# A change to a kernel

A Trainium2 kernel in Tile for eight cores. Each change is traced through the code before it is run; then its result is given, and at the end why.

## The reference

~~~python
import jax, jax.numpy as jnp
from jax import lax
import numpy as np
D_MODEL = 1024
BATCH = 1
SEQ = 256
DEPTH = 2
CONV_CH = 512
CONV_K = 3
GLA_HEADS = 4
GLA_DK = 64
GLA_DV = 128
GLA_KW = GLA_HEADS * GLA_DK
GLA_VW = GLA_HEADS * GLA_DV
GLA_RANK = 16
GLA_TAU = 16.0
GLA_CHUNK = 64
N_BRANCH = 2
IN_SIZES = (CONV_CH, CONV_CH, CONV_CH, GLA_KW, GLA_KW, GLA_VW, GLA_VW, GLA_RANK, D_MODEL, D_MODEL)
IN_COLS = 3 * CONV_CH + 2 * GLA_KW + 2 * GLA_VW + GLA_RANK + 2 * D_MODEL
D_FF = 2816
N_EXPERTS = 8
TOP_K = 2
D_FF_EXPERT = 3584
N_DENSE = (DEPTH + 1) // 2
N_MOE = DEPTH // 2
EPS = 1e-6
kernel_name = "hybrid_conv_gla_moe_block"
def rmsnorm(x, g):
    xf = x.astype(jnp.float32)
    y = xf * lax.rsqrt(jnp.mean(xf * xf, axis=-1, keepdims=True) + EPS)
    return (y * g.astype(jnp.float32)).astype(x.dtype)
def short_conv(u, w):
    c = u.shape[-1]
    return lax.conv_general_dilated(u, w.astype(u.dtype)[:, None, :], window_strides=(1,),
                                    padding=[(CONV_K - 1, 0)],
                                    dimension_numbers=("NWC", "WIO", "NWC"),
                                    feature_group_count=c)
def gla(q, k, v, log_a):
    bn, t, h, dk = q.shape
    dv = v.shape[-1]
    L = GLA_CHUNK
    n = t // L
    def to_chunks(z):
        return z.astype(jnp.float32).reshape(bn, n, L, h, z.shape[-1]).transpose(1, 0, 3, 2, 4)
    qc, kc, vc, gc = (to_chunks(z) for z in (q * (dk ** -0.5), k, v, log_a))
    causal = jnp.tril(jnp.ones((L, L), dtype=bool))
    def step(S, inp):
        q_, k_, v_, g_ = inp
        b = jnp.cumsum(g_, axis=-2)
        o_inter = jnp.einsum("bhlk,bhkv->bhlv", q_ * jnp.exp(b), S)
        diff = b[:, :, :, None, :] - b[:, :, None, :, :]
        decay = jnp.exp(jnp.where(causal[:, :, None], diff, -jnp.inf))
        scores = jnp.einsum("bhik,bhjk,bhijk->bhij", q_, k_, decay)
        o = o_inter + jnp.einsum("bhij,bhjv->bhiv", scores, v_)
        b_last = b[:, :, -1:, :]
        S = jnp.exp(b_last[:, :, 0, :])[..., None] * S + jnp.einsum(
            "bhjk,bhjv->bhkv", k_ * jnp.exp(b_last - b), v_)
        return S, o
    S0 = jnp.zeros((bn, h, dk, dv), jnp.float32)
    _, o = lax.scan(step, S0, (qc, kc, vc, gc))
    return o.transpose(1, 0, 3, 2, 4).reshape(bn, t, h, dv)
def token_mixer(hn, w_in, w_a2, b_a, conv_w, gla_norm_g, w_branch, w_out):
    bn, t, _ = hn.shape
    p = hn @ w_in
    idx, acc = [], 0
    for s in IN_SIZES[:-1]:
        acc += s
        idx.append(acc)
    xc, gb_c, gc_c, q, k, v, g_out, a_low, gate_a, gate_b = jnp.split(p, idx, axis=-1)
    y_a = gb_c * short_conv(gc_c * xc, conv_w)
    log_a = jax.nn.log_sigmoid((a_low @ w_a2 + b_a).astype(jnp.float32)) / GLA_TAU
    o = gla(q.reshape(bn, t, GLA_HEADS, GLA_DK), k.reshape(bn, t, GLA_HEADS, GLA_DK),
            v.reshape(bn, t, GLA_HEADS, GLA_DV), log_a.reshape(bn, t, GLA_HEADS, GLA_DK))
    o = rmsnorm(o, gla_norm_g).astype(hn.dtype).reshape(bn, t, GLA_VW)
    y_b = o * jax.nn.silu(g_out)
    ya_d = y_a @ w_branch[0]
    yb_d = y_b @ w_branch[1]
    merged = jax.nn.sigmoid(gate_a) * ya_d + jax.nn.sigmoid(gate_b) * yb_d
    return merged @ w_out
def swiglu(h, w_gate, w_up, w_down):
    return (jax.nn.silu(h @ w_gate) * (h @ w_up)) @ w_down
def moe(h, w_router, w_gate, w_up, w_down):
    logits = (h @ w_router).astype(jnp.float32)
    top_l, top_i = lax.top_k(logits, TOP_K)
    top_w = jax.nn.softmax(top_l, axis=-1)
    gates = jnp.sum(jax.nn.one_hot(top_i, N_EXPERTS, dtype=jnp.float32) * top_w[..., None],
                    axis=-2).astype(h.dtype)
    y = jnp.zeros_like(h)
    for e in range(N_EXPERTS):
        y = y + gates[..., e:e + 1] * swiglu(h, w_gate[e], w_up[e], w_down[e])
    return y
def setup_float32(seed: int = 0) -> dict:
    key = jax.random.key(0)
    ks = jax.random.split(key, 24)
    f32 = jnp.float32
    def nrm(k, shape, fan_in):
        return jax.random.normal(k, shape, f32) * (fan_in ** -0.5)
    def gain(k, shape):
        return 1.0 + 0.02 * jax.random.normal(k, shape, f32)
    return {
        "x": jax.random.normal(ks[0], (BATCH, SEQ, D_MODEL), f32),
        "ln1_g": gain(ks[1], (DEPTH, D_MODEL)),
        "w_in": nrm(ks[2], (DEPTH, D_MODEL, IN_COLS), D_MODEL),
        "w_a2": nrm(ks[3], (DEPTH, GLA_RANK, GLA_KW), GLA_RANK),
        "b_a": 0.1 * jax.random.normal(ks[4], (DEPTH, GLA_KW), f32),
        "conv_w": nrm(ks[5], (DEPTH, CONV_K, CONV_CH), CONV_K),
        "gla_norm_g": gain(ks[6], (DEPTH, GLA_DV)),
        "w_branch": nrm(ks[7], (DEPTH, N_BRANCH, CONV_CH, D_MODEL), CONV_CH),
        "w_out": nrm(ks[8], (DEPTH, D_MODEL, D_MODEL), D_MODEL),
        "ln2_g": gain(ks[9], (DEPTH, D_MODEL)),
        "ffn_w_gate": nrm(ks[10], (N_DENSE, D_MODEL, D_FF), D_MODEL),
        "ffn_w_up": nrm(ks[11], (N_DENSE, D_MODEL, D_FF), D_MODEL),
        "ffn_w_down": nrm(ks[12], (N_DENSE, D_FF, D_MODEL), D_FF),
        "w_router": nrm(ks[13], (N_MOE, D_MODEL, N_EXPERTS), D_MODEL),
        "moe_w_gate": nrm(ks[14], (N_MOE, N_EXPERTS, D_MODEL, D_FF_EXPERT), D_MODEL),
        "moe_w_up": nrm(ks[15], (N_MOE, N_EXPERTS, D_MODEL, D_FF_EXPERT), D_MODEL),
        "moe_w_down": nrm(ks[16], (N_MOE, N_EXPERTS, D_FF_EXPERT, D_MODEL), D_FF_EXPERT),
        "final_g": gain(ks[17], (D_MODEL,)),
    }
def reference_float32(x, ln1_g, w_in, w_a2, b_a, conv_w, gla_norm_g, w_branch, w_out, ln2_g,
              ffn_w_gate, ffn_w_up, ffn_w_down, w_router, moe_w_gate, moe_w_up, moe_w_down,
              final_g):
    for l in range(DEPTH):
        x = x + token_mixer(rmsnorm(x, ln1_g[l]), w_in[l], w_a2[l], b_a[l], conv_w[l],
                            gla_norm_g[l], w_branch[l], w_out[l])
        h = rmsnorm(x, ln2_g[l])
        j = l // 2
        if l % 2 == 0:
            x = x + swiglu(h, ffn_w_gate[j], ffn_w_up[j], ffn_w_down[j])
        else:
            x = x + moe(h, w_router[j], moe_w_gate[j], moe_w_up[j], moe_w_down[j])
    return rmsnorm(x, final_g)
_drawn_inputs = setup_float32
def setup_float32(seed=0):
    import zlib
    import numpy as np
    out = dict(_drawn_inputs(seed))
    spreads = {}
    factors = {}
    for name, (base, spread) in spreads.items():
        noise = np.random.default_rng([zlib.crc32(name.encode()), seed]).standard_normal(out[name].shape)
        drawn = base * np.exp(spread * noise) if base else spread * noise
        out[name] = __import__('jax').numpy.asarray(drawn.astype(out[name].dtype))
    for name, factor in factors.items():
        out[name] = (out[name] * factor).astype(out[name].dtype)
    return out
def setup_inputs():
    return {k: jnp.asarray(v).astype(jnp.bfloat16) for k, v in setup_float32(0).items()}
def reference(**inputs):
    out = reference_float32(**{k: v.astype(jnp.float32) for k, v in inputs.items()})
    return jax.tree.map(lambda v: v.astype(jnp.bfloat16), out)
~~~

## The kernel

This version passes the check below.

~~~python
import numpy as np
import concourse.bass as bass
from concourse import mybir
BF = mybir.dt.bfloat16
F32 = mybir.dt.float32
I32 = mybir.dt.int32
AF = mybir.ActivationFunctionType
OP = mybir.AluOpType
AX = mybir.AxisListType
GROUP = [list(range(8))]
ALL8 = ("core_a", "core_b", "hbm")
TP4 = ("core_a", "core_b")
EPS = 1e-6
CLAMP = 1e17
LNEXP = "natural_log_exp_and_others"
SILU = "silu_and_others"
QUEUE_US = 3.2
def input_shard_spec():
    return {
        "w_a2": (None, None, TP4),
        "b_a": (None, TP4),
        "conv_w": (None, None, TP4),
        "w_branch": (None, None, None, ALL8),
        "w_out": (None, None, ALL8),
        "ffn_w_gate": (None, None, ALL8),
        "ffn_w_up": (None, None, ALL8),
        "ffn_w_down": (None, ALL8, None),
        "ln2_g": (None, ALL8),
        "w_router": (None, ALL8, None),
        "moe_w_gate": (None, "hbm", None, TP4),
        "moe_w_up": (None, "hbm", None, TP4),
        "moe_w_down": (None, "hbm", TP4, None),
    }
def kernel(tc, ins, outs):
    import ml_dtypes
    nc = tc.nc
    V, S, T, P = nc.vector, nc.scalar, nc.tensor, nc.gpsimd
    bf = ml_dtypes.bfloat16
    pid = nc.partition_id()
    head = pid // 2
    half = pid % 2
    ident_np = np.eye(128, dtype=np.float32)
    tri_np = np.triu(np.ones((128, 128), np.float32))
    m0_np = np.concatenate([tri_np, np.ones((128, 128), np.float32)], 1)
    sel_np = np.zeros((128, 2, 32), np.float32)
    for p in range(128):
        for t in range(2):
            sel_np[p, t, 2 * (p % 16) + t] = 1.0
    cbf_np = np.concatenate(
        [ident_np, m0_np, np.triu(np.ones((128, 128), np.float32), 1),
         sel_np.reshape(128, 64)], 1).astype(bf)
    d_cbf = nc.inline_tensor(cbf_np, name="c_bf")
    NCB = cbf_np.shape[1]
    from contextlib import ExitStack
    es = ExitStack()
    cst = es.enter_context(tc.sbuf_pool(name="cst", bufs=1))
    wexp = es.enter_context(tc.sbuf_pool(name="wexp", bufs=7))
    cb = cst.tile([128, NCB], BF, name="cb")
    pairf = cst.tile([128, 4, 32], F32, name="pairf")
    pairb = cst.tile([128, 32], F32, name="pairb")
    identb = cb[:, 0:128]
    m0 = cb[:, 128:384]
    tri_s = cb[:, 384:512]
    sel = cb[:, 512:576].rearrange("p (t m) -> p t m", t=2)
    onesb = cst.tile([128, 128], BF, name="onesb")
    onesf = cst.tile([128, 128], F32, name="onesf")
    iota = cst.tile([128, 256], BF, name="iota")
    epst = cst.tile([128, 1], F32, name="epst")
    x_loc = cst.tile([128, 256], F32, name="x_loc")
    emat = cst.tile([128, 1024], BF, name="emat")
    fgb = cst.tile([128, 256], BF, name="fgb")
    V.memset(onesb[:], 1.0)
    V.memset(onesf[:], 1.0)
    V.memset(epst[:], EPS)
    NOSYNC = mybir.DependencyInfo(mybir.DependencyClass.NoSync, mybir.DependencyReason.DATA)
    def act_table(name, after):
        p = S.preload_act_table_set(name)
        tc.add_manual_dep(p.ins, after.ins.name, NOSYNC, reason="table switch behind its last user")
        return p
    class Exchange:
        def __init__(self, outs_):
            self.cm = tc.collective(replica_groups=GROUP, shared_outs=outs_, sems=len(outs_))
            self.cc = self.cm.__enter__()
            self.sems = list(self.cc.sems)
        def post(self, dst, src, **kw):
            sem = self.sems.pop(0)
            kw = kw or dict(repeat="R p f -> S p R f")
            return dst, sem, self.cc.remote_dma_broadcast_einops(dst, src, remote_sem=sem, **kw)
        def wait(self, posted):
            dst, sem, inc = posted
            self.cc.wait_inc(sem, inc, acquire=[dst])
        def send(self, dst, src, **kw):
            self.wait(self.post(dst, src, **kw))
        def close(self):
            self.cm.__exit__(None, None, None)
    wg_v = ins["moe_w_gate"][0].rearrange("e (k p) n -> e p k n", p=128)
    wu_v = ins["moe_w_up"][0].rearrange("e (k p) n -> e p k n", p=128)
    wd_v = ins["moe_w_down"][0].rearrange("e (k p) n -> e p k n", p=128)
    fp = ExitStack()
    fw = fp.enter_context(tc.sbuf_pool(name="fw", bufs=1))
    act = fp.enter_context(tc.sbuf_pool(name="act", bufs=1))
    ps = fp.enter_context(tc.psum_pool(name="ps", bufs=8))
    SYNC = mybir.DependencyInfo(mybir.DependencyClass.Sync, mybir.DependencyReason.DATA)
    issued = []
    def D(out, in_, us, limit=QUEUE_US):
        inst = nc.sync.dma_start(out=out, in_=in_).ins
        tot = us
        for prev, pus in reversed(issued):
            if limit is None:
                break
            if tot + pus > limit:
                tc.add_manual_dep(inst, prev.name, SYNC, reason="bounded load queue")
                break
            tot += pus
        issued.append((inst, us))
    def bank():
        return ps.tile([128, 2, 256], F32, name="bk")
    xt = act.tile([128, 2, 1024], BF, name="xt", tag="ag", bufs=4)
    xv = ins["x"][0].rearrange("(t p) d -> p t d", p=128)
    xl = act.tile([128, 2, 128], BF, name="xl")
    wi0 = fw.tile([128, 8, 656], BF, name="wi0")
    wb0 = fw.tile([128, 8, 128], BF, name="wb0")
    wo0 = fw.tile([128, 8, 128], BF, name="wo0")
    wf = fw.tile([128, 8, 704], BF, name="wf")
    wdn = fw.tile([128, 3, 1024], BF, name="wdn")
    wi1 = fw.tile([128, 8, 656], BF, name="wi1")
    wb1 = fw.tile([128, 8, 128], BF, name="wb1")
    wo1 = fw.tile([128, 8, 128], BF, name="wo1")
    wa2 = fw.tile([16, 2, 2, 64], BF, name="wa2")
    wa2r = fw.tile([16, 2, 64], BF, name="wa2r")
    wrb = fw.tile([128, 8], BF, name="wrb")
    veca = fw.tile([8, 128], BF, name="veca")
    vecb = fw.tile([8, 128], BF, name="vecb")
    vba = fw.tile([2, 128], BF, name="vba")
    vecc = fw.tile([3, 128], BF, name="vecc")
    sf = fw.tile([128, 21], F32, name="sf")
    role = fw.tile([128, 3], F32, name="role")
    V.memset(role[:, 0::2], 1.0)
    V.memset(role[:, 1:2], 0.0)
    def win(l):
        return ins["w_in"][l].rearrange("(k p) n -> p k n", p=128)
    P.dma_start(out=veca[0:8, :], in_=ins["ln1_g"][0].rearrange("(k p) -> k p", p=128))
    P.dma_start(out=identb, in_=d_cbf[:, 0:128])
    D(xt[:, 0, :], xv[:, 0, :], 0.8, None)
    D(xt[:, 1, :], xv[:, 1, :], 0.8, None)
    D(wi0[:, :, 640:656], win(0)[:, :, 3072:3088], 0.45, None)
    S.preload_act_table_set(LNEXP)
    for d in range(2):
        P.dma_start(out=vba[:, d * 64:d * 64 + 64], in_=ins["b_a"][:, :])
    P.dma_start(out=wa2r[:], in_=ins["w_a2"].rearrange("l r n -> r l n"))
    P.dma_start(out=vecb[0:6, :], in_=ins["conv_w"].rearrange("l t c -> (l t) c"))
    P.dma_start(out=vecb[6:8, :], in_=ins["gla_norm_g"][:, :])
    P.dma_start(out=cb[:, 128:NCB], in_=d_cbf[:, 128:NCB])
    P.dma_start(out=vecc[0:2, :], in_=ins["ln2_g"][:, :])
    P.dma_start(out=vecc[2:3, :], in_=ins["ln1_g"][1:2, bass.ds(pid * 128, 128)])
    P.dma_start(out=wrb[:], in_=ins["w_router"][0])
    def load_layer(l, wi, wb, wo, lim):
        w = win(l)
        if l == 1:
            D(wi[:, :, 640:656], w[:, :, 3072:3088], 0.45, lim)
        for c in range(2):
            D(wi[:, :, c * 64:c * 64 + 64],
              w[:, :, bass.ds(head * 64 + half * (head * 64 - 512 - 192 * c) + (1536 + 256 * c), 64)], 0.73, lim)
        for dst, off in ((256, head * 128 + half * -2560 + 2560), (128, head * 128 + half * -1536 + 2048)):
            for k in range(0, 8, 4):
                D(wi[:, k:k + 4, dst:dst + 128], w[:, k:k + 4, bass.ds(off, 128)], 0.73, lim)
        for j in range(2):
            for k in range(0, 8, 4):
                D(wi[:, k:k + 4, 384 + 128 * j:512 + 128 * j],
                  w[:, k:k + 4, bass.ds(pid * 128 + 3088 + 1024 * j, 128)], 0.73, lim)
        for r in range(2):
            D(wb[:, r::2, :], ins["w_branch"][l, 1 - r].rearrange("(h i) n -> i h n", i=128), 0.73, lim)
        for k in range(0, 8, 4):
            D(wo[:, k:k + 4, :], ins["w_out"][l].rearrange("(k p) n -> p k n", p=128)[:, k:k + 4, :],
              0.73, lim)
    load_layer(0, wi0, wb0, wo0, None)
    for q in range(4):
        D(fgb[q * 32:(q + 1) * 32, :],
          ins["final_g"][q * 256:(q + 1) * 256].unsqueeze(0).broadcast_to([32, 256]), 0.1)
    dcw = fw.tile([128, 2, 3, 128], BF, name="dcw")
    def conv_diag(l):
        for j in range(3):
            c = sf[:, 8 + 3 * l + j:9 + 3 * l + j]
            if l == 0:
                P.tensor_scalar(dcw[:, l, j, :], identb, c, None, OP.mult)
            else:
                S.mul(dcw[:, l, j, :], identb, c)
    for i, n in enumerate(("ffn_w_gate", "ffn_w_up")):
        for k in range(0, 8, 2):
            D(wf[:, k:k + 2, i * 352:(i + 1) * 352],
              ins[n][0].rearrange("(k p) n -> p k n", p=128)[:, k:k + 2, :], 0.55)
    for q in range(3):
        n = 128 if q < 2 else 96
        for c in range(0, 1024, 512):
            D(wdn[0:n, q, c:c + 512], ins["ffn_w_down"][0, q * 128:q * 128 + n, c:c + 512], 0.43)
    load_layer(1, wi1, wb1, wo1, QUEUE_US)
    g_f, g_m1, g_moe = sf[:, 18:19], sf[:, 20:21], sf[:, 19:20]
    P.iota(iota[:], pattern=[[1, 256]], base=0, channel_multiplier=0,
           allow_small_or_imprecise_dtypes=True)
    wtiles = {}
    def load_w(e, j, pool, lim=QUEUE_US):
        src = (wg_v, wu_v, wd_v)[j][e]
        w = pool.tile([128, 7168], BF, name="w", tag="w")
        w = w[:].rearrange("p (k n) -> p k n", n=src.shape[2])
        for k in range(src.shape[1]):
            D(w[:, k, :], src[:, k, :], 0.75, lim)
        wtiles[e, j] = w
    def rstd_from(ss, n, name, pool):
        l = pool.tile([128, n], F32, name=name + "l")
        r = pool.tile([128, n], F32, name=name + "r")
        S.activation(l[:], ss, AF.Ln, bias=epst[:], scale=1.0 / 1024.0)
        S.activation(r[:], l[:], AF.Exp, scale=-0.5)
        return r
    E = mybir.EngineType
    msched = tc.manual_schedule(engines={E.PE, E.Activation, E.DVE, E.Pool})
    msched.__enter__()
    wm = bank()
    def dummy(n):
        for _ in range(n):
            T.matmul(wm[:, 0, 0:128], lhsT=onesb[:], rhs=onesb[:], start=True, stop=True)
    roleg, rolec = role[:, bass.ds(half, 1)], role[:, bass.ds(half + 1, 1)]
    rs_ = fw.tile([128, 4], F32, name="rs_")
    V.tensor_scalar(rs_[:, 0:1], roleg, 0.125, None, OP.mult)
    V.tensor_scalar(rs_[:, 1:2], roleg, -0.5, None, OP.mult)
    V.tensor_copy(rs_[:, 2:3], rolec)
    V.tensor_copy(rs_[:, 3:4], roleg)
    role_g = rs_[:, 3:4]
    q_scale, n_scale, c_scale = rs_[:, 0:1], rs_[:, 1:2], rs_[:, 2:3]
    dummy(20)
    hT = act.tile([128, 8, 256], BF, name="hT0", tag="ag", bufs=4)
    ss0 = act.tile([128, 2], F32, name="ss0")
    junk = act.tile([128, 1024], BF, name="junk", tag="gs")
    def sumsq(t):
        S.activation(junk[:], xt[:, t, :], AF.Square, accum_out=ss0[:, t:t + 1])
    sumsq(0)
    pts = [[ps.tile([128, 8, 128], BF, name="bk") for _ in range(2)] for _ in range(2)]
    def transposes(t):
        for k in range(8):
            T.transpose(pts[t][k // 4][:, k % 4, :], xt[:, t, k * 128:(k + 1) * 128], identb)
    def scaled(t, b):
        V.tensor_tensor(hT[:, 4 * b:4 * b + 4, t * 128:t * 128 + 128], pts[t][b][:, 0:4, :],
                        sf[:, 4 * b:4 * b + 4].unsqueeze(2).broadcast_to([128, 4, 128]), OP.mult)
    pva = ps.tile([128, 8, 128], BF, name="bk")
    T.transpose(pva[:, 0, 0:8], veca[:], identb[0:8, 0:8])
    transposes(0)
    V.tensor_copy(sf[:, 0:8], pva[:, 0, 0:8])
    scaled(0, 0)
    scaled(0, 1)
    transposes(1)
    sumsq(1)
    for k in range(6, 8):
        S.mul(hT[:, k, 128:256], pts[1][1][:, k - 4, :], sf[:, k:k + 1])
    scaled(1, 0)
    V.tensor_tensor(hT[:, 4:6, 128:256], pts[1][1][:, 0:2, :],
                    sf[:, 4:6].unsqueeze(2).broadcast_to([128, 2, 128]), OP.mult)
    P.tensor_copy(wa2[:], wa2r[:].unsqueeze(2).broadcast_to([16, 2, 2, 64]))
    P.tensor_copy(xl[:], xt[:, :, bass.ds(pid * 128, 128)])
    dummy(10)
    def sigmoid3(out, in_, tmp):
        S.activation(tmp, in_, AF.Exp, scale=-1.0)
        S.activation(tmp, tmp, AF.Ln, bias=1.0)
        S.activation(out, tmp, AF.Exp, scale=-1.0)
    def warm(rhs, n):
        b = bank()
        k = rhs.shape[0]
        for _ in range(n):
            T.matmul(b[:, 0, :], lhsT=onesb[0:k, :], rhs=rhs, start=True, stop=True)
    def norm_begin(ag):
        if ag is None:
            sst = ss0
        else:
            sst = act.tile([128, 2], F32, name="sst")
            V.tensor_reduce(sst[:], ag[1][:].rearrange("p r t -> p t r"), axis=AX.X, op=OP.add)
        l = act.tile([128, 2], F32, name="rnl")
        r = act.tile([128, 2], F32, name="rnr")
        S.activation(l[:], sst[:], AF.Ln, bias=epst[:], scale=1.0 / 1024.0)
        S.activation(r[:], l[:], AF.Exp, scale=-0.5)
        dg = act.tile([128, 2, 128], F32, name="dg")
        V.tensor_tensor(dg[:], identb.unsqueeze(1).broadcast_to([128, 2, 128]),
                        r[:].unsqueeze(2).broadcast_to([128, 2, 128]), OP.mult)
        return l, dg
    def norm_bcast(dg):
        pr = bank()
        T.matmul(pr[:, 0, :], lhsT=onesf[:], rhs=dg[:].rearrange("p a b -> p (a b)"),
                 start=True, stop=True)
        return pr
    def norm_copy(pr):
        R = act.tile([128, 256], F32, name="R")
        S.copy(R[:], pr[:, 0, :])
        return R
    def send_norm(g, ex, ag, ags):
        pay = act.tile([128, 256], BF, name="pay")
        pss_ = act.tile([128, 2], F32, name="pss_")
        sq = act.tile([128, 256], BF, name="sqx")
        S.activation(sq[:], x_loc[:], AF.Square)
        V.tensor_scalar(pay[:], x_loc[:], g, None, OP.mult)
        pss = bank()
        for t in range(2):
            T.matmul(pss[:, 0, t:t + 1], lhsT=sq[:, t * 128:(t + 1) * 128], rhs=onesb[:, 0:1],
                     start=True, stop=True)
        V.tensor_copy(pss_[:], pss[:, 0, 0:2])
        posted = [ex.post(ag[:], pay[:]), ex.post(ags[:].bitcast(I32), pss_[:].bitcast(I32))]
        for q in posted:
            ex.wait(q)
        warm(sq[:], 20)
    def mixer(l, rhs, agn, wi, wb, wo, ex, agY, ag2):
        A = lambda shape, name, dt=F32: act.tile(shape, dt, name=name)
        lo, hi = slice(0, 64), slice(64, 128)
        b32 = lambda ap: ap.rearrange("p (a b) -> p a b", b=32)
        bal, gn = sf[:, 16 + l:17 + l], sf[:, 14 + l:15 + l]
        def proj(out, c0, c1):
            for k in range(8):
                T.matmul(out, lhsT=wi[:, k, c0:c1], rhs=rhs(k), start=(k == 0), stop=(k == 7))
        rl, dg = norm_begin(agn)
        pa = bank()
        proj(pa[0:16, 0, :], 640, 656)
        if l == 0:
            vec_bias()
        al = A([16, 256], "al", BF)
        S.copy(al[:], pa[0:16, 0, :])
        R = norm_copy(norm_bcast(dg))
        pz = bank()
        T.matmul(pz[:, 0, :], lhsT=wa2[:, l].rearrange("p a b -> p (a b)"), rhs=al[:], start=True, stop=True)
        az = A([128, 256], "az")
        tz = A([128, 256], "tz")
        zr = A([128, 256], "zr")
        V.tensor_tensor(zr[:], pz[:, 0, :], R[:], OP.mult)
        if l == 0:
            vec_late()
        pq = bank()
        proj(pq[:, 0, :], 0, 128)
        S.activation(az[:], zr[:], AF.Abs, bias=bal)
        S.activation(az[:], az[:], AF.Exp, scale=-1.0)
        V.tensor_scalar(tz[:], zr[:], bal, 0.0, OP.add, OP.min)
        ks = A([128, 256], "ks")
        S.activation(az[:], az[:], AF.Ln, bias=1.0)
        pd = bank()
        proj(pd[:, 0, :], 256, 384)
        qs = A([128, 4, 32], "qs")
        pq8 = b32(pq[lo, 0, :])
        for h in range(2):
            sl = slice(64 * h, 64 * h + 64)
            V.scalar_tensor_tensor(qs[sl], pq8[:, h::2, :], q_scale[lo], b32(R[lo, :])[:, h::2, :],
                                   OP.mult, OP.mult)
        dd = A([128, 256], "dd")
        S.copy(ks[lo, :], pq[hi, 0, :])
        S.copy(ks[hi, :], pq[hi, 0, :])
        ee = A([128, 256], "ee")
        S.copy(ee[:], pq[:, 0, :])
        pv = bank()
        for t in range(2):
            for k in range(8):
                T.matmul(pv[:, t, 0:128], lhsT=rhs(k)[:, t * 128:(t + 1) * 128],
                         rhs=wi[:, k, 128:256], start=(k == 0), stop=(k == 7))
        if l == 0:
            conv_diag(0)
        rtok2 = A([128, 2], "rtok2")
        u = A([128, 258], "u", BF)
        P.memset(u[:, 0:2], 0.0)
        pe = bank()
        proj(pe[:, 0, :], 128, 256)
        eb = A([128, 256], "eb")
        b16 = A([128, 8, 32], "b16")
        b16f = b16[:].rearrange("p a b -> p (a b)")
        V.tensor_tensor_scan(b16f, tz[:], az[:], 0.0, OP.add, OP.subtract)
        rb = A([128, 4], "rb")
        dq = A([128, 4, 32], "dq")
        for h in range(2):
            sl = slice(64 * h, 64 * h + 64)
            V.tensor_scalar(rb[sl, :], b16[sl, h::2, 15], 1.0 / 16.0, None, OP.mult)
        for h in range(2):
            sl = slice(64 * h, 64 * h + 64)
            V.tensor_tensor(dq[sl], b16[sl, h::2, :],
                            b16[sl, h::2, 15:16].broadcast_to([64, 4, 32]), OP.subtract)
        V.tensor_tensor(dd[:], pd[:, 0, :], R[:], OP.mult)
        P.tensor_tensor(ee[:], ee[:], R[:], OP.mult)
        P.tensor_tensor(u[:, 2:258], dd[:], ee[:], OP.mult)
        st = [bank(), bank()]
        vs = A([128, 2, 128], "vs", BF)
        qp = A([128, 4, 32], "qp", BF)
        kps = []
        for p in range(4):
            n = 128 if p < 2 else 256
            ek = act.tile([128, 256], F32, name="ek", bufs=3)
            S.activation(ek[:, 0:n], b16f[:, 0:n], AF.Exp, scale=-1.0 / 16.0, bias=rb[:, p:p + 1])
            if p == 0:
                S.activation(dq[:], dq[:], AF.Exp, scale=1.0 / 16.0)
            kp = act.tile([128, 256], BF, name="kp", bufs=4)
            V.scalar_tensor_tensor(kp[:, 0:n], ek[:, 0:n], CLAMP, ks[:, 0:n], OP.min, OP.mult)
            kps.append(kp)
            if p == 0:
                V.scalar_tensor_tensor(qp[:], dq[:], CLAMP, qs[:], OP.min, OP.mult)
        S.activation(rtok2[:], rl[:], AF.Exp, scale=-1.0)
        for t in range(2):
            S.mul(vs[:, t, :], pv[:, t, 0:128], rtok2[:, t:t + 1])
        V.scalar_tensor_tensor(eb[:], pe[:, 0, :], c_scale, R[:], OP.mult, OP.mult)
        po = bank()
        for p in range(4):
            if p == 2:
                for j in range(3):
                    T.matmul(po[:, 0, :], lhsT=dcw[:, l, j, :], rhs=u[:, j:j + 256], start=(j == 0), stop=False)
            for h in range(2):
                sl = slice(64 * h, 64 * h + 64)
                T.matmul(st[h][:, 0, p * 32:(p + 1) * 32], lhsT=kps[p][sl, 0:128], rhs=qp[sl, p, :],
                         start=True, stop=True)
                if p >= 2:
                    T.matmul(st[h][:, 1, (p - 2) * 32:(p - 1) * 32], lhsT=kps[p][sl, 128:256],
                             rhs=qp[sl, p, :], start=True, stop=True)
        pg = bank()
        def gate_mm(j, k0, k1):
            for k in range(k0, k1):
                T.matmul(pg[:, j, :], lhsT=wi[:, k, 384 + 128 * j:512 + 128 * j], rhs=rhs(k),
                         start=(k == 0), stop=(k == 7))
        gate_mm(0, 0, 5)
        sg = A([128, 256], "sg")
        S.activation(sg[:], dd[:], AF.Exp, scale=-1.0)
        S.activation(sg[:], sg[:], AF.Ln, bias=1.0)
        s0 = A([128, 8, 32], "s0", BF)
        s1 = A([128, 4, 32], "s1", BF)
        m3 = b32(m0)
        for h in range(2):
            V.tensor_tensor(s0[:, h::2, :], b32(st[h][:, 0, 0:128]), m3[:, h::2, :], OP.mult)
        for h in range(2):
            V.tensor_tensor(s1[:, h::2, :], b32(st[h][:, 1, 0:64]), m3[:, h:4:2, :], OP.mult)
        S.activation(sg[:], sg[:], AF.Exp, scale=-1.0)
        T.matmul(po[:, 0, :], lhsT=vs[:, 0, :], rhs=s0[:].rearrange("p a b -> p (a b)"),
                 start=False, stop=False)
        T.matmul(po[:, 0, 128:256], lhsT=vs[:, 1, :], rhs=s1[:].rearrange("p a b -> p (a b)"),
                 start=False, stop=True)
        gate_mm(0, 5, 8)
        y = A([128, 256], "y", BF)
        osq = A([128, 256], "osq", BF)
        S.activation(osq[:], po[:, 0, :], AF.Square)
        pn = bank()
        T.matmul(pn[:, 0, :], lhsT=onesb[:], rhs=osq[:], start=True, stop=True)
        gate_mm(1, 0, 8)
        V.scalar_tensor_tensor(sg[:], sg[:], gn, dd[:], OP.mult, OP.mult)
        V.tensor_tensor(sg[:], sg[:], eb[:], OP.add)
        V.tensor_tensor(sg[:], po[:, 0, :], sg[:], OP.mult)
        ln = A([128, 256], "ln")
        S.activation(ln[:], pn[:, 0, :], AF.Ln, bias=epst[:], scale=1.0 / 128.0)
        S.activation(ln[:], ln[:], AF.Exp, scale=n_scale)
        V.tensor_tensor(y[:], sg[:], ln[:], OP.mult)
        ex.send(agY[:], y[:])
        if l == 0:
            conv_diag(1)
            later_small()
        gt = A([128, 2, 256], "gt")
        gs = act.tile([128, 2, 256], F32, name="gs", tag="gs")
        for j in range(2):
            V.tensor_tensor(gs[:, j], pg[:, j], R[:], OP.mult)
            sigmoid3(gt[:, j], gs[:, j], gs[:, j])
        if l == 0:
            pt = ps.tile([128, 8, 128], BF, name="bk")
            for t in range(2):
                T.transpose(pt[:, t, :], xl[:, t, :], identb)
            V.tensor_copy(x_loc[:], pt[:, 0:2, :].rearrange("p a b -> p (a b)"))
            vec_later()
        warm(s0[:].rearrange("p a b -> p (a b)"), 18)
        pyb = bank()
        pya = bank()
        for r, py in ((0, pyb), (1, pya)):
            for c in range(r, 8, 2):
                T.matmul(py[:, 0, :], lhsT=wb[:, c, :], rhs=agY[:, c, :], start=(c == r), stop=(c == 6 + r))
        ma = A([128, 256], "ma")
        mb = A([128, 256], "mb")
        V.tensor_tensor(mb[:], pyb[:, 0, :], gt[:, 1, :], OP.mult)
        V.tensor_tensor(ma[:], pya[:, 0, :], gt[:, 0, :], OP.mult)
        mg = A([128, 256], "mg", BF)
        V.tensor_tensor(mg[:], ma[:], mb[:], OP.add)
        ex.send(ag2[:], mg[:])
        warm(mg[:], 16)
        px = bank()
        for c in range(8):
            T.matmul(px[:, 0, :], lhsT=wo[:, c, :], rhs=ag2[:, c, :], start=(c == 0), stop=(c == 7))
        V.tensor_tensor(x_loc[:], px[:, 0, :], x_loc[:], OP.add)
    def vec_bias():
        T.transpose(pva[:, 1, 0:2], vba[:], identb[0:2, 0:2])
        V.tensor_copy(sf[:, 16:18], pva[:, 1, 0:2])
    def vec_late():
        pvb = ps.tile([128, 8, 128], BF, name="bk")
        T.transpose(pvb[:, 0, 0:8], vecb[:], identb[0:8, 0:8])
        V.tensor_scalar(sf[:, 8:14], pvb[:, 0, 0:6], c_scale, None, OP.mult)
        V.tensor_scalar(sf[:, 14:16], pvb[:, 0, 6:8], role_g, None, OP.mult)
    def vec_later():
        pvc = ps.tile([128, 8, 128], BF, name="bk")
        T.transpose(pvc[:, 0, 0:3], vecc[:], identb[0:3, 0:3])
        V.tensor_copy(sf[:, 18:21], pvc[:, 0, 0:3])
    def later_small():
        P.memset(emat[:], 0.0)
        P.tensor_copy(emat[:, bass.ds(pid * 128, 128)], identb)
        V.tensor_reduce(pairb[:], identb.rearrange("p (j m) -> p m j", m=32), axis=AX.X, op=OP.add)
        V.tensor_scalar(pairf[:], pairb[:].unsqueeze(1).broadcast_to([128, 4, 32]), 1.0 / 1024.0, None,
                        OP.mult)
    def agbuf():
        return act.tile([128, 8, 256], BF, name="ag", tag="ag", bufs=4)
    agY, ag2, agN = agbuf(), agbuf(), agbuf()
    agsN = act.tile([128, 8, 2], F32, name="ags")
    ex = Exchange([agY[:], ag2[:], agN[:], agsN[:].bitcast(I32)])
    mixer(0, lambda k: hT[:, k, :], None, wi0, wb0, wo0, ex, agY, ag2)
    send_norm(g_f, ex, agN, agsN)
    ex.close()
    ag = (agN, agsN)
    for i in range(7):
        load_w(i // 3, i % 3, wexp)
    fas = [act.tile([128, 256], BF, name=f"fa{q}", tag=("y", "mg", "fa")[q]) for q in range(3)]
    NQ = (128, 128, 96)
    agf, fpart, agN = agbuf(), agbuf(), agbuf()
    agsN = act.tile([128, 8, 2], F32, name="ags2")
    ex = Exchange([agf[:], agN[:], agsN[:].bitcast(I32)])
    _, dg = norm_begin(ag)
    pfs = []
    R = None
    PIECES = ((0, slice(0, 256)), (1, slice(0, 256)), (2, slice(0, 128)), (2, slice(128, 256)))
    for q, tok in PIECES:
        n = NQ[q]
        if tok.start == 0:
            pfs.append(bank())
        for gu in range(2):
            o = gu * 352 + q * 128
            for k in range(8):
                T.matmul(pfs[q][0:n, gu, tok], lhsT=wf[:, k, o:o + n], rhs=ag[0][:, k, tok],
                         start=(k == 0), stop=(k == 7))
        if R is None:
            R = norm_copy(norm_bcast(dg))
    frs = []
    def ffn_tail(i):
        (q, tok), (fr, fs) = PIECES[i], frs[i]
        V.tensor_tensor(fas[q][0:NQ[q], tok], fr[0:NQ[q], 1, tok], fs[0:NQ[q], tok], OP.mult)
    for i, (q, tok) in enumerate(PIECES):
        n, w = NQ[q], tok.stop - tok.start
        fr = act.tile([128, 2, 256], F32, name="fr", tag=("gs", "gt")[i % 2])
        fs = act.tile([128, 256], F32, name="fs", tag=("ma", "mb")[i % 2])
        for gu in range(2):
            V.tensor_tensor(fr[0:n, gu, tok], pfs[q][0:n, gu, tok], R[0:n, tok], OP.mult)
        sigmoid3(fs[0:n, tok], fr[0:n, 0, tok], fs[0:n, tok])
        V.tensor_tensor(fr[0:n, 1, tok], fr[0:n, 0, tok], fr[0:n, 1, tok], OP.mult)
        frs.append((fr, fs))
        if i:
            ffn_tail(i - 1)
    ffn_tail(3)
    pds = [bank() for _ in range(8)]
    for q, tok in PIECES:
        n = NQ[q]
        for d in range(8):
            T.matmul(pds[d][:, 0, tok], lhsT=wdn[0:n, q, d * 128:(d + 1) * 128], rhs=fas[q][0:n, tok],
                     start=(q == 0), stop=(q == 2), skip_group_check=True)
    for d in range(8):
        (S.copy if d % 2 else V.tensor_copy)(fpart[:, d, :], pds[d][:, 0, :])
    ex.send(agf[:], fpart[:], rearrange="R p S f -> S p R f")
    warm(fas[2][0:96], 20)
    px = bank()
    for c in range(8):
        T.matmul(px[:, 0, :], lhsT=identb, rhs=agf[:, c, :], start=(c == 0), stop=(c == 7))
    V.tensor_tensor(x_loc[:], px[:, 0, :], x_loc[:], OP.add)
    send_norm(g_m1, ex, agN, agsN)
    ex.close()
    agY, ag2 = agbuf(), agbuf()
    ag5 = cst.tile([128, 8, 292], BF, name="ag5")
    ex = Exchange([agY[:], ag2[:], ag5[:].bitcast(I32)])
    mixer(1, lambda k: agN[:, k, :], (agN, agsN), wi1, wb1, wo1, ex, agY, ag2)
    pay = cst.tile([128, 292], BF, name="pay5")
    xgb = act.tile([128, 256], BF, name="xgb", tag="y")
    xgl = act.tile([128, 256], BF, name="xgl", tag="mg")
    sq = act.tile([128, 256], BF, name="sqx")
    xhi = cst.tile([128, 256], BF, name="xhi")
    xlo = cst.tile([128, 256], BF, name="xlo")
    S.activation(sq[:], x_loc[:], AF.Square)
    V.tensor_scalar(xgb[:], x_loc[:], g_moe, None, OP.mult)
    V.scalar_tensor_tensor(xgl[:], x_loc[:], g_moe, xgb[:], OP.mult, OP.subtract)
    p5 = bank()
    p6 = ps.tile([128, 8, 128], BF, name="bk")
    for t in range(2):
        T.transpose(p6[:, t, :], xgb[:, t * 128:(t + 1) * 128], identb)
    S.copy(pay[:, 0:256], p6[:, 0:2, :].rearrange("p a b -> p (a b)"))
    for t in range(2):
        ts = slice(t * 128, (t + 1) * 128)
        T.matmul(p5[:, 0, t * 9:t * 9 + 1], lhsT=sq[:, ts], rhs=onesb[:, 0:1], start=True, stop=True)
    for t in range(2):
        ts = slice(t * 128, (t + 1) * 128)
        for first, xx in ((True, xgb), (False, xgl)):
            T.matmul(p5[:, 0, t * 9 + 1:t * 9 + 9], lhsT=xx[:, ts], rhs=wrb[:], start=first, stop=not first)
    V.tensor_copy(pay[:, 256:292].bitcast(F32), p5[:, 0, 0:18])
    ex.send(ag5[:].bitcast(I32), pay[:].bitcast(I32))
    ex.close()
    V.tensor_copy(xhi[:], x_loc[:])
    V.tensor_tensor(xlo[:], x_loc[:], xhi[:], OP.subtract)
    fp.close()
    mp = ExitStack()
    W2 = mp.enter_context(tc.sbuf_pool(name="w2", bufs=3, reuse_waits="tile"))
    for i in range(7, 10):
        load_w(i // 3, i % 3, W2)
    M = mp.enter_context(tc.sbuf_pool(name="moe", bufs=1, reuse_waits="tile"))
    pm = mp.enter_context(tc.psum_pool(name="pm", bufs=1))
    yt = M.tile([128, 8, 256], BF, name="yt")
    sls = [M.tile([128, 256], F32, name=f"sl{i}") for i in range(2)]
    for i in range(2):
        P.memset(sls[i][:], 0.0)
    P.memset(yt[:], 0.0)
    acc = [[pm.tile([128, 512], F32, name=f"acc{t}{n}") for n in range(2)] for t in range(2)]
    gub = [pm.tile([128, 2, 256], F32, name=f"gu{i}") for i in range(2)]
    yb = [pm.tile([128, 2, 256], F32, name=f"yb{i}") for i in range(2)]
    for q in gub + yb:
        V.memset(q[:], 0.0)
    rot = [gub[0], gub[1], yb[0], yb[1]]
    rot_i = [0]
    def nxt():
        rot_i[0] += 1
        return rot[rot_i[0] % 4]
    for first, part_ in ((True, xhi), (False, xlo)):
        for t in range(2):
            for n in range(2):
                T.matmul(acc[t][n][:], lhsT=part_[:, t::2], rhs=emat[:, n * 512:(n + 1) * 512],
                         start=first, stop=False, skip_group_check=True)
    def warm5(n):
        for _ in range(n):
            T.matmul(yb[1][:, 0, :], lhsT=onesb[:], rhs=xhi[:], start=True, stop=True)
    warm5(14)
    lt = M.tile([128, 2, 9], F32, name="lt")
    V.tensor_reduce(lt[:].rearrange("p t j -> p (t j)"),
                    ag5[:, :, 256:292].bitcast(F32).rearrange("p r j -> p j r"), axis=AX.X, op=OP.add)
    lg = lt[:, :, 1:9]
    srt = M.tile([128, 2, 8], F32, name="srt")
    mk = M.tile([128, 2, 8], BF, name="mk")
    for t in range(2):
        V.max(srt[:, t, :], lg[:, t, :])
    V.tensor_tensor(mk[:], lg, srt[:, :, 1:2].broadcast_to([128, 2, 8]), OP.is_ge)
    rl = M.tile([128, 2], F32, name="rl")
    rs5 = M.tile([128, 2], F32, name="rs5")
    S.activation(rl[:], lt[:, :, 0], AF.Ln, bias=epst[:], scale=1.0 / 1024.0)
    S.activation(rs5[:], rl[:], AF.Exp, scale=-0.5)
    nm1 = M.tile([128, 2], F32, name="nm1")
    V.scalar_tensor_tensor(nm1[:], srt[:, :, 0], -1.0, rs5[:], OP.mult, OP.mult)
    pc = gub[0]
    T.matmul(pc[:, 0, 0:8], lhsT=tri_s, rhs=mk[:, 0, :], start=True, stop=True)
    T.matmul(pc[:, 0, 8:16], lhsT=tri_s, rhs=mk[:, 1, :], start=True, stop=False)
    T.matmul(pc[:, 0, 8:16], lhsT=onesb[:], rhs=mk[:, 0, :], start=False, stop=True)
    T.matmul(pc[:, 0, 16:24], lhsT=onesb[:], rhs=mk[:, 0, :], start=True, stop=False)
    T.matmul(pc[:, 0, 16:24], lhsT=onesb[:], rhs=mk[:, 1, :], start=False, stop=True)
    ex = M.tile([128, 2, 8], F32, name="ex")
    for t in range(2):
        lastexp = S.activation(ex[:, t, :], lg[:, t, :], AF.Exp, bias=nm1[:, t:t + 1], scale=rs5[:, t:t + 1])
    act_table(SILU, lastexp)
    cnt = M.tile([128, 24], I32, name="cnt")
    ovf = M.tile([128, 8], F32, name="ovf")
    pos2 = M.tile([128, 2, 8], F32, name="pos2")
    posg = M.tile([128, 2, 4], F32, name="posg")
    pe_ = M.tile([128, 4, 2, 256], BF, name="pe_")
    pgt = M.tile([128, 4, 2, 256], BF, name="pgt")
    gsl = M.tile([128, 4, 2, 256], BF, name="gsl")
    def onehot(eng, dst, e, scale):
        for t in range(2):
            eng.tensor_scalar(dst[:, e, t, :], iota[:], posg[:, t, e:e + 1], scale(t), OP.is_equal, OP.mult)
    V.tensor_scalar(cnt[:, 0:8], pc[:, 0, 16:24], 1.0, None, OP.max)
    V.scalar_tensor_tensor(pos2[:].rearrange("p t e -> p (t e)"), pc[:, 0, 0:16], 1.0,
                           mk[:].rearrange("p t e -> p (t e)"), OP.add, OP.mult)
    V.tensor_scalar(posg[:], pos2[:, :, bass.ds(half * 4, 4)], -1.0, None, OP.add)
    onehot(V, pe_, 0, lambda t: rs5[:, t:t + 1])
    onehot(P, pe_, 1, lambda t: rs5[:, t:t + 1])
    V.tensor_scalar(ovf[:], pc[:, 0, 16:24], 128.5, None, OP.is_gt)
    V.tensor_scalar(cnt[:, 8:16], ovf[:], 127.0, 1.0, OP.mult, OP.add)
    V.tensor_scalar(cnt[:, 16:24], ovf[:], 511.0, 1.0, OP.mult, OP.add)
    def shapes(i, top):
        regs = [T.alloc_register(f"cn{i}_{j}") for j in range(4)]
        T.reg_load(regs, cnt[0:1, bass.ds(half * 4 + 8 * i, 4)])
        vals = [T.snap(r, min_val=1, max_val=top) for r in regs]
        sr = [T.shape_register(4 * i + j) for j in range(4)]
        T.move_shape(sr, [((1, r),) for r in vals])
        return sr
    srn = shapes(0, 256)
    warm5(6)
    def widths(eng, nm):
        regs = [eng.alloc_register(f"w{nm}{j}") for j in range(4)]
        eng.reg_load(regs, cnt[0:1, bass.ds(half * 4, 4)])
        vals = [eng.snap(r, min_val=1, max_val=256) for r in regs]
        one = [eng.shape_register(j) for j in range(4)]
        two = [eng.shape_register(4 + j) for j in range(4)]
        eng.move_shape(one, [((1, r),) for r in vals])
        eng.move_shape(two, [((256, 2), (1, r)) for r in vals])
        return one, two
    swn, swn2 = widths(S, "s")
    vwn, vwn2 = widths(V, "v")
    def evac2(j, e, dst, src):
        if j % 2 == 0:
            S.activation(dst.shape_from_register(swn2[e]), src.shape_from_register(swn2[e]), AF.Copy)
        else:
            V.tensor_copy(dst.shape_from_register(vwn2[e]), src.shape_from_register(vwn2[e]))
    hxs = {}
    def gather_tokens(e):
        hx = M.tile([128, 8, 256], BF, name="he", tag="b4", bufs=4)
        for k2 in range(4):
            pb = nxt()
            for kk in range(2):
                for t in range(2):
                    r = k2 * 2 + kk
                    T.matmul(pb[:, kk, :].shape_from_register(srn[e]),
                             lhsT=ag5[:, r, t * 128:(t + 1) * 128],
                             rhs=pe_[:, e, t, :].shape_from_register(srn[e]),
                             start=(t == 0), stop=(t == 1))
            evac2(k2, e, hx[:, k2 * 2:k2 * 2 + 2, :], pb[:])
        hxs[e] = hx
    gather_tokens(0)
    sro = shapes(1, 128)
    src = shapes(2, 512)
    exm = M.tile([128, 2, 8], F32, name="exm")
    den = M.tile([128, 2], F32, name="den")
    rden = M.tile([128, 2], F32, name="rden")
    gte = M.tile([128, 2, 4], F32, name="gte")
    V.tensor_tensor(exm[:], ex[:], mk[:], OP.mult)
    V.tensor_reduce(den[:], exm[:], axis=AX.X, op=OP.add)
    V.reciprocal(rden[:], den[:])
    V.tensor_tensor(gte[:], exm[:, :, bass.ds(half * 4, 4)],
                    rden[:].unsqueeze(2).broadcast_to([128, 2, 4]), OP.mult)
    onehot(P, pgt, 0, lambda t: gte[:, t, 0:1])
    acs, ysbs = {}, {}
    def gate_up(e, m):
        if m == 0:
            acs[e] = M.tile([128, 7, 256], BF, name="ac", bufs=2)
        pb = nxt()
        for i in range(2):
            for k in range(8):
                T.matmul(pb[:, i, :].shape_from_register(srn[e]),
                         lhsT=wtiles[e, i][:, k, m * 128:(m + 1) * 128],
                         rhs=hxs[e][:, k, :].shape_from_register(srn[e]),
                         start=(k == 0), stop=(k == 7))
        sl_ = sls[m % 2]
        a = S.activation(sl_[:].shape_from_register(swn[e]), pb[:, 0, :].shape_from_register(swn[e]), AF.Silu)
        V.tensor_tensor(acs[e][:, m, :], pb[:, 1, :], sl_[:], OP.mult)
        return a
    def slots(e):
        tbv = nxt()[:].rearrange("p a b -> p (a b)").bitcast(BF)
        for ov in range(2):
            for t in range(2):
                T.transpose(tbv[:, ov * 256 + t * 128:ov * 256 + (t + 1) * 128],
                            pgt[:, e, t, ov * 128:(ov + 1) * 128], identb)
        V.tensor_copy(gsl[:, e].rearrange("p a b -> p (a b)"), tbv[:, 0:512])
    yts = {}
    def down(e):
        wd = wtiles[e, 2]
        yts[e] = yt
        for j in range(4):
            pb = nxt()
            for i in range(2):
                d = 2 * j + i
                for m in range(7):
                    T.matmul(pb[:, i, :].shape_from_register(srn[e]), lhsT=wd[:, m, d * 128:(d + 1) * 128],
                             rhs=acs[e][:, m, :].shape_from_register(srn[e]), start=(m == 0), stop=(m == 6))
            evac2(j, e, yt[:, 2 * j:2 * j + 2, :], pb[:])
    def to_slots(e, n):
        pb = nxt()[:].rearrange("p a b -> p (a b)")
        for d in range(4):
            T.matmul(pb[:, d * 128:(d + 1) * 128].shape_from_register(sro[e]),
                     lhsT=yts[e][:, n * 4 + d, 128:256], rhs=identb.shape_from_register(sro[e]),
                     start=True, stop=True)
        pbh = nxt()[:].rearrange("p a b -> p (a b)").bitcast(BF)
        for d in range(4):
            T.transpose(pbh[:, d * 128:(d + 1) * 128], yts[e][:, n * 4 + d, 0:128], identb)
        y1 = M.tile([128, 512], BF, name=f"y1{n}")
        y0 = M.tile([128, 512], BF, name=f"y0{n}")
        V.tensor_copy(y0[:], pbh[:, 0:512])
        S.copy(y1[:], pb)
        ysbs[e, 0, n], ysbs[e, 1, n] = y0, y1
    def combine(e, n):
        for t in range(2):
            T.matmul(acc[t][n][:], lhsT=gsl[:, e, 0, t::2], rhs=ysbs[e, 0, n][:],
                     start=False, stop=False, skip_group_check=True)
        for t in range(2):
            T.matmul(acc[t][n][:].shape_from_register(src[e]), lhsT=gsl[:, e, 1, t::2],
                     rhs=ysbs[e, 1, n][:].shape_from_register(src[e]),
                     start=False, stop=(e == 3), skip_group_check=True)
    for e in range(4):
        for m in range(7):
            lastsilu = gate_up(e, m)
            if e and 1 <= m < 5:
                (to_slots if m < 3 else combine)(e - 1, (m - 1) % 2)
        if e == 0:
            load_w(3, 1, wexp)
            load_w(3, 2, wexp)
        if e == 3:
            act_table(LNEXP, lastsilu)
        slots(e)
        if e < 3:
            gather_tokens(e + 1)
            onehot(P, pgt, e + 1, lambda t: gte[:, t, e + 1:e + 2])
        if e < 2:
            onehot(P, pe_, e + 2, lambda t: rs5[:, t:t + 1])
        down(e)
    agx = M.tile([128, 2, 2, 512], BF, name="agx", tag="b4", bufs=4)
    part = M.tile([128, 2, 2, 512], BF, name="part", tag="b4", bufs=4)
    ago = M.tile([128, 8, 256], BF, name="ago", tag="b4", bufs=4)
    ex = Exchange([agx[:, 0], agx[:, 1], ago[0:64], ago[64:128]])
    for n in range(2):
        to_slots(3, n)
    posted = []
    for n in range(2):
        combine(3, n)
        S.copy(part[:, n, 0, :], acc[0][n][:])
        V.tensor_copy(part[:, n, 1, :], acc[1][n][:])
        posted.append(ex.post(agx[:, n], part[:, n], rearrange="R (S i) t n -> S (R i) t n", sizes={"i": 16}))
    for q in posted:
        ex.wait(q)
    pfin = gub[0]
    for q in range(4):
        for t in range(2):
            T.matmul(pfin[q * 32:(q + 1) * 32, 0, :], lhsT=sel[:, t, :],
                     rhs=agx[:, q // 2, t, (q % 2) * 256:(q % 2) * 256 + 256], start=(t == 0), stop=(t == 1))
    fj = M.tile([128, 256], F32, name="fj")
    fss = M.tile([128, 1], F32, name="fss")
    S.activation(fj[:], pfin[:, 0, :], AF.Square, accum_out=fss[:])
    pss = gub[1]
    T.matmul(pss[:, 0, 0:1], lhsT=pairf[:].rearrange("p a b -> p (a b)"), rhs=fss[:], start=True, stop=True)
    fl = M.tile([128, 1], F32, name="fl")
    S.activation(fl[:], pss[:, 0, 0:1], AF.Ln, bias=epst[:])
    S.activation(fl[:], fl[:], AF.Exp, scale=-0.5)
    fo = M.tile([128, 256], BF, name="fo")
    V.scalar_tensor_tensor(fo[:], pfin[:, 0, :], fl[:], fgb[:], OP.mult, OP.mult)
    for q in [ex.post(ago[h], fo[h]) for h in (slice(0, 64), slice(64, 128))]:
        ex.wait(q)
    ex.close()
    ov_ = outs[0][0].rearrange("(r m) (q f) -> q m r f", r=8, q=4)
    for q in range(4):
        (nc.sync if q % 2 == 0 else S).dma_start(out=ov_[q], in_=ago[q * 32:(q + 1) * 32])
    msched.__exit__(None, None, None)
    mp.close()
    es.close()
~~~

## The check

Each version is built for the chip and then run in the instruction-level simulator with its race detector on. The run must end, and the outputs must be finite and agree with the reference within bounds. A version can fail by a data race, a semaphore race, a deadlock, NaN or inf, wrong values, a read of memory that it has not written, or a refusal by the build. The simulator fills memory that was never written with NaN and refuses most reads of bytes that still belong to an earlier tile. Tile gives a tile its slot at its first write; tiles of one tag take their slots in the order in which the code first writes them, while other ready work may be reordered; a deadlock over slots is found when the kernel is built.

## Change 1, to the kernel above

~~~diff
--- before.py
+++ after.py
@@ -678,28 +678,33 @@
         eng.move_shape(one, [((1, r),) for r in vals])
         eng.move_shape(two, [((256, 2), (1, r)) for r in vals])
         return one, two
+    vwn, vwn2 = widths(V, "v")
     swn, swn2 = widths(S, "s")
-    vwn, vwn2 = widths(V, "v")
     def evac2(j, e, dst, src):
         if j % 2 == 0:
             S.activation(dst.shape_from_register(swn2[e]), src.shape_from_register(swn2[e]), AF.Copy)
         else:
             V.tensor_copy(dst.shape_from_register(vwn2[e]), src.shape_from_register(vwn2[e]))
     hxs = {}
-    def gather_tokens(e):
-        hx = M.tile([128, 8, 256], BF, name="he", tag="b4", bufs=4)
-        for k2 in range(4):
-            pb = nxt()
-            for kk in range(2):
-                for t in range(2):
-                    r = k2 * 2 + kk
-                    T.matmul(pb[:, kk, :].shape_from_register(srn[e]),
-                             lhsT=ag5[:, r, t * 128:(t + 1) * 128],
-                             rhs=pe_[:, e, t, :].shape_from_register(srn[e]),
-                             start=(t == 0), stop=(t == 1))
-            evac2(k2, e, hx[:, k2 * 2:k2 * 2 + 2, :], pb[:])
-        hxs[e] = hx
-    gather_tokens(0)
+    def gather_tokens(e, k2):
+        if k2 == 0:
+            hxs[e] = M.tile([128, 8, 256], BF, name="he", tag="b4", bufs=4)
+        pb = nxt()
+        for kk in range(2):
+            for t in range(2):
+                r = k2 * 2 + kk
+                T.matmul(pb[:, kk, :].shape_from_register(srn[e]),
+                         lhsT=ag5[:, r, t * 128:(t + 1) * 128],
+                         rhs=pe_[:, e, t, :].shape_from_register(srn[e]),
+                         start=(t == 0), stop=(t == 1))
+        evac2(k2, e, hxs[e][:, k2 * 2:k2 * 2 + 2, :], pb[:])
+    for k2 in range(4):
+        gather_tokens(0, k2)
+    regs = [S.alloc_register(f"wo{j}") for j in range(4)]
+    S.reg_load(regs, cnt[0:1, bass.ds(half * 4 + 8, 4)])
+    vals = [S.snap(r, min_val=1, max_val=128) for r in regs]
+    swo = [S.shape_register(8 + j) for j in range(4)]
+    S.move_shape(swo, [((128, 4), (1, r)) for r in vals])
     sro = shapes(1, 128)
     src = shapes(2, 512)
     exm = M.tile([128, 2, 8], F32, name="exm")
@@ -711,7 +716,10 @@
     V.reciprocal(rden[:], den[:])
     V.tensor_tensor(gte[:], exm[:, :, bass.ds(half * 4, 4)],
                     rden[:].unsqueeze(2).broadcast_to([128, 2, 4]), OP.mult)
-    onehot(P, pgt, 0, lambda t: gte[:, t, 0:1])
+    for e in range(4):
+        onehot(P, pgt, e, lambda t: gte[:, t, e:e + 1])
+        if e < 2:
+            onehot(P, pe_, e + 2, lambda t: rs5[:, t:t + 1])
     acs, ysbs = {}, {}
     def gate_up(e, m):
         if m == 0:
@@ -738,14 +746,23 @@
     def down(e):
         wd = wtiles[e, 2]
         yts[e] = yt
-        for j in range(4):
-            pb = nxt()
+        pbs = {}
+        def mm(j, ms):
+            if j not in pbs:
+                pbs[j] = nxt()
             for i in range(2):
                 d = 2 * j + i
-                for m in range(7):
-                    T.matmul(pb[:, i, :].shape_from_register(srn[e]), lhsT=wd[:, m, d * 128:(d + 1) * 128],
-                             rhs=acs[e][:, m, :].shape_from_register(srn[e]), start=(m == 0), stop=(m == 6))
-            evac2(j, e, yt[:, 2 * j:2 * j + 2, :], pb[:])
+                for m in ms:
+                    T.matmul(pbs[j][:, i, :].shape_from_register(srn[e]), lhsT=wd[:, m, d * 128:(d + 1) * 128],
+                             rhs=acs[e][:, m, :].shape_from_register(srn[e]), start=(m == 0), stop=(m == 6),
+                             skip_group_check=True)
+        for j in range(2):
+            mm(j, range(6))
+        for j in range(4):
+            mm(j, range(6, 7) if j < 2 else range(7))
+            evac2(j, e, yt[:, 2 * j:2 * j + 2, :], pbs[j][:])
+            if e == 3 and j == 2:
+                to_slots(3, 0)
     def to_slots(e, n):
         pb = nxt()[:].rearrange("p a b -> p (a b)")
         for d in range(4):
@@ -758,7 +775,8 @@
         y1 = M.tile([128, 512], BF, name=f"y1{n}")
         y0 = M.tile([128, 512], BF, name=f"y0{n}")
         V.tensor_copy(y0[:], pbh[:, 0:512])
-        S.copy(y1[:], pb)
+        S.activation(y1[:].rearrange("p (a b) -> p a b", a=4).shape_from_register(swo[e]),
+                     pb.rearrange("p (a b) -> p a b", a=4).shape_from_register(swo[e]), AF.Copy)
         ysbs[e, 0, n], ysbs[e, 1, n] = y0, y1
     def combine(e, n):
         for t in range(2):
@@ -771,29 +789,29 @@
     for e in range(4):
         for m in range(7):
             lastsilu = gate_up(e, m)
+            if e and m == 0:
+                slots(e - 1)
             if e and 1 <= m < 5:
                 (to_slots if m < 3 else combine)(e - 1, (m - 1) % 2)
+            if e < 3 and 2 <= m < 6:
+                gather_tokens(e + 1, m - 2)
+            if e == 3 and m == 5:
+                slots(3)
         if e == 0:
             load_w(3, 1, wexp)
             load_w(3, 2, wexp)
         if e == 3:
             act_table(LNEXP, lastsilu)
-        slots(e)
-        if e < 3:
-            gather_tokens(e + 1)
-            onehot(P, pgt, e + 1, lambda t: gte[:, t, e + 1:e + 2])
-        if e < 2:
-            onehot(P, pe_, e + 2, lambda t: rs5[:, t:t + 1])
         down(e)
     agx = M.tile([128, 2, 2, 512], BF, name="agx", tag="b4", bufs=4)
     part = M.tile([128, 2, 2, 512], BF, name="part", tag="b4", bufs=4)
     ago = M.tile([128, 8, 256], BF, name="ago", tag="b4", bufs=4)
     ex = Exchange([agx[:, 0], agx[:, 1], ago[0:64], ago[64:128]])
-    for n in range(2):
-        to_slots(3, n)
     posted = []
     for n in range(2):
         combine(3, n)
+        if n == 0:
+            to_slots(3, 1)
         S.copy(part[:, n, 0, :], acc[0][n][:])
         V.tensor_copy(part[:, n, 1, :], acc[1][n][:])
         posted.append(ex.post(agx[:, n], part[:, n], rearrange="R (S i) t n -> S (R i) t n", sizes={"i": 16}))
~~~

### Trace

1. The hunks in order.
 - `vwn, vwn2 = widths(V, "v")` moves ahead of the Activation call; registers only.
 - `gather_tokens(e)` becomes `gather_tokens(e, k2)`: one rotating PSUM bank per call, `he` tile of tag `b4` made at `k2 == 0`. Four calls follow for expert 0.
 - New Activation registers `wo0..3` and shape registers 8 to 11, loaded from `cnt` columns 8 to 15.
 - All `onehot` builds of `pgt`, and of `pe_` 2 and 3, move ahead of the expert loop.
 - `down(e)`: banks 0 and 1 get m = 0..5 first, then m = 6 is added per bank; `skip_group_check=True`; for e = 3 `to_slots(3, 0)` runs after j = 2.
 - `to_slots`: the `y1` copy gets a register width.
 - Expert loop: `slots(e - 1)` at m = 0, gathers at m = 2..5, `slots(3)` at m = 5 of the last expert.
 - Tail: `to_slots(3, 1)` sits after `combine(3, 0)`.

2. Register order. `widths(V, "v")` loads from `cnt[0:1, ...0..7]`, written by `V.tensor_scalar(cnt[:, 0:8], ...)` earlier in the text. The two calls touch different engines' registers and share nothing but a read of `cnt`. This closes.

3. Gather pieces. For e = 0, k2 = 0..3 the calls take four banks in rotation, as the former loop did. `hxs[e]` is made at k2 = 0 and its slices 0:2, 2:4, 4:6, 6:8 are filled by k2 = 0, 1, 2, 3. For expert e+1 they run at m = 2, 3, 4, 5, so k2 = 0..3 and all eight slices exist before `gate_up(e+1, 0)` reads `hxs[e+1]`. In each bank the kk = 0 group (t = 0 start, t = 1 stop) ends before kk = 1 starts, so a clear of written-bits by the second start falls on a finished sum. Closed by the loop nesting `for kk` outside `for t`.

4. Are the one-hots ready? `gather_tokens(2)` is issued during e = 1 and reads `pe_[:, 2]`, now written before the expert loop. The lambdas use `e` late, but `onehot` calls them at once inside the same trip, so e = 0 gives `gte[:, t, 0:1]` and e = 3 gives `gte[:, t, 3:4]`. `pe_` for e = 0, 1 gives indices 2 and 3, with 0 and 1 built earlier. Every index has one writer before its first reader.

5. The new shape. `cnt[:, 8:16]` is 127·ovf + 1, so a width is 1 or 128; the pattern `((128, 4), (1, r))` covers columns 0, 128, 256, 384, or all 512. The PSUM source has those same columns written by the four `sro` matmuls. The reader `ysbs[e, 1, n][:].shape_from_register(src[e])` reads 511·ovf + 1, so 1 or 512 columns. With width 1 the one column read is column 0, which was written; with 128, all 512 are. `ovf` sets both, so no unwritten column of `y1` is read. Shape indices 8 to 11 on Activation match the highest indices used on the tensor queue (4·2 + 3 = 11). ScalarE may read fp32 PSUM and write bf16 SBUF. This closes.

6. `slots`. `slots(e - 1)` at m = 0 of expert e writes `gsl[:, e - 1]`; `combine(e - 1, ...)` reads it at m = 3 and 4. `slots(3)` at m = 5 precedes `combine(3, 0)` in the tail. Each use of a rotating bank ends with its copy before the bank comes round again, and Tile orders the reuse. Nothing found.

7. Bank rotation in `down`. Calls: `mm(0)` takes bank a, `mm(1)` bank b, `mm(2)` bank c, `mm(3)` bank d for e < 3, all different. For e = 3, `to_slots(3, 0)` takes d and then a, and `mm(3)` takes b. Banks a and b have been read by `evac2(0)` and `evac2(1)` in program order by then, so their contents are no longer needed. `to_slots(3, 0)` reads `yt` chunks 0..3, produced by j = 0 and 1. It closes.

8. The accumulation inside one bank of `down`. Each bank is `pm.tile([128, 2, 256], F32)`, that is 2·256·4 = 2048 bytes per partition: exactly one bank. Halves i = 0 and i = 1 are columns 0..255 and 256..511 of the same bank, on all 128 partitions. Is only one group open at a time?
 - `mm(0, range(6))`, i = 0: m = 0 with `start=True`, m = 1..5 accumulate; no stop, the group stays open with six products summed.
 - Same call, i = 1: m = 0 has `start=True`, for `pbs[0][:, 1, :]`. By the Trainium skill's PSUM page, a start clears the written-bits of the whole 2 KiB bank on the quadrants written, whatever columns it names. The bits of half 0 are now clear; its data stays.
 - `mm(1, range(6))` repeats this in the next bank.
 - Back at j = 0, `mm(0, range(6, 7))`, i = 0: m = 6 has `start=False`. Its bits are clear, so it overwrites: half 0 holds only the m = 6 product, and m = 0..5 are gone.
 - i = 1, m = 6: its bits were set by its own m = 0..5, and nothing with start came since, so it adds properly.

 The removed loop ran m = 0..6 to the end for i = 0 before i = 1 started, so its clear fell on a complete sum.

9. Could something keep the bits of half 0 set? The matmuls are on one queue under `tc.manual_schedule`, and the skill says matmuls start and complete in program order. No matmul without start touches half 0 between the clear and m = 6. `V.memset(q[:], 0.0)` does not change bits, and register widths shorten the columns written but not the region cleared. `skip_group_check=True` asks for the group check to be skipped, which removes the refusal that could otherwise be expected. No line restores the partial sum.

10. Size of the error. Affected are d = 2j + 0 for j = 0, 1, so d = 0 and d = 2, for all four experts on each core. Of the seven 128-row slices of the down product, six are lost there. So two of eight output chunks, 256 of 1024 columns of D_MODEL, get roughly one seventh of the expert products. These reach the output through `to_slots`, `combine`, `acc` and the final norm. The residual part from `xhi` and `xlo` is intact, so the result is finite, but the expert contribution in those columns is mostly absent, for every token. The overwritten data are valid fp32 products, so no NaN appears. All accesses are ordered, so no race arises either.

11. Remaining tail. `combine(3, 0)` needs `ysbs[3, *, 0]` from `to_slots(3, 0)` inside `down(3)`, which is in place. `to_slots(3, 1)` comes before `combine(3, 1)` and reads `yt` chunks 4..7, complete after j = 3. `y00` and `y10` are rewritten after `combine(2, 0)` at m = 3 of e = 3. `agx`, `part` and `ago` follow four `he` tiles on four `b4` slots, and the last reads of the `he` tiles are in `gate_up` calls already issued; no slot cycle appears.

12. Weighing. One fault is found and it is certain on every schedule: the split accumulation in `down` opens two groups with a start each in one bank, and the second erases the first group's bits. It predicts finite outputs with 256 wrong columns. The register-width copy and the moved one-hots hold up. The forecast is wrong values.

Verdict before the run: it gives wrong values (chance of passing: 3 in 100).

### Result

The version gave wrong values.

~~~text
AssertionError: relative error 1.342959e-01 > 2e-2
assert 0.13429594921703 < 0.02
~~~

## Trying a fix

Step 8 found it: in `down`, both halves `i` start in one bank while `mm(j, range(6))` leaves them open. That fits relative error 1.342959e-01 (asserted as 0.13429594921703 < 0.02). The repair needs one start per bank, on `i == 0`, keeping the split.

~~~diff
--- before.py
+++ after.py
@@ -755,5 +755,5 @@
                 for m in ms:
                     T.matmul(pbs[j][:, i, :].shape_from_register(srn[e]), lhsT=wd[:, m, d * 128:(d + 1) * 128],
-                             rhs=acs[e][:, m, :].shape_from_register(srn[e]), start=(m == 0), stop=(m == 6),
+                             rhs=acs[e][:, m, :].shape_from_register(srn[e]), start=(m == 0 and i == 0), stop=(m == 6),
                              skip_group_check=True)
         for j in range(2):
~~~

The `i = 0` start clears the bits of the whole bank, so half 1 at m = 0 overwrites and later adds, while half 0 keeps its bits for m = 6. Both halves use the same width `srn[e]` and all 128 partitions, and the queue keeps the order. Tile counts, space and rotation stay as they were. The remaining risk is a fault elsewhere in the change, hidden by the wrong values; the trace shows none, so passing is likely. Chance of passing: 87 in 100.

The patched version passed the check.

The run confirms that one start per bank, on `i == 0`, brings the outputs within bounds with the split and every other hunk kept; no hunk was tested alone, and the patched version was not run on a chip. The patch cures the fault and adds no wait. It gives up half 1's own start, so that half relies on the `i == 0` start ahead of it, for j = 2 and 3 too. `skip_group_check=True` stays.

## Why change 1 failed

The rule is on the Trainium skill's PSUM page: a matmul with the start flag clears the written-bits of the whole bank on its quadrants and leaves the data, and one without it overwrites where the bit is clear. The removed loop was protected because half 0 finished before half 1 started. A chip would be harmed: the page says the overwrite was measured there, with no error.

The trace in hindsight. Step 8 decided it, and the bank order in step 7 holds. The "256 wrong columns" of step 12 counts only the wrong sums: the final norm takes its mean square over all 1024 columns, so the other 768 are rescaled as well. The result settles that wrong values, not a race or a refusal, come first. The patched version keeps the diff's other edits, so the run bears out together, in the simulator and for the widths that its token counts gave, what steps 3, 4, 5, 6 and 11 closed. Step 9's reading of `skip_group_check=True` as what removed a refusal rests on the flag's name.

To carry over. When an accumulation is split or interleaved with another, check that no other start falls in the same PSUM bank and quadrants between its first product and its last.
